# A change to a kernel

A Trainium2 kernel in raw Bass. Each change is traced through the code before it is run; then its result is given, and at the end why.

## The inputs

From the reference program:

~~~python
D_MODEL = 1024
BATCH = 1
SEQ = 256
DEPTH = 1
CTX_LEN = 256
GRID_W = 64
HEAD_DIM = 64
GQA_HEADS = 8
GQA_KV_HEADS = 2
GQA_GROUP = GQA_HEADS // GQA_KV_HEADS
DIFF_HEADS = 4
DIFF_V_DIM = 2 * HEAD_DIM
MIX_WIDTH = GQA_HEADS * HEAD_DIM + DIFF_HEADS * DIFF_V_DIM
A_Q_COLS = GQA_HEADS * HEAD_DIM
A_KV_COLS = GQA_KV_HEADS * HEAD_DIM
B_QK_COLS = DIFF_HEADS * 2 * HEAD_DIM
B_V_COLS = DIFF_HEADS * DIFF_V_DIM
QKV_COLS = A_Q_COLS + 2 * A_KV_COLS + 2 * B_QK_COLS + B_V_COLS
Q_BLOCK = 128
ROPE_THETA = 10000.0
N_EXPERTS = 32
TOP_K = 4
D_FF = D_MODEL
SWIGLU_ALPHA = 1.702
SWIGLU_LIMIT = 7.0
EXPERT_BLOCK = 128
N_MOD = 6
EPS = 1e-6
DEPTH_2 = 2
N_MIXERS = 2
N_RET = (DEPTH_2 + 1) // 2
N_S5 = DEPTH_2 // 2
RET_HEADS = 4
RET_DK = D_MODEL // RET_HEADS
RET_DV = 2 * RET_DK
RET_QK = RET_HEADS * RET_DK
RET_V = RET_HEADS * RET_DV
RET_PROJ = 2 * RET_QK + 2 * RET_V
RET_CHUNK = 128
ROPE_BASE = 10000.0
S5_GROUP = 16
S5_GROUPS = D_MODEL // S5_GROUP
S5_STATE = 64
def setup_inputs(seed=0):
    out = dict(first_inputs(seed))
    for name, value in second_inputs(seed + 1).items():
        if name != "x":
            out[name + "_2"] = value
    return out
def setup_inputs(seed=0):
    import zlib
    import numpy as np
    out = dict(_drawn_inputs(seed))
    spreads = {}
    factors = {'g_attn': 3.538,
     'gqa_q_norm': 8.0,
     'gqa_k_norm': 8.0,
     'b_router': 3.978,
     'b_in': 8.0,
     'b_out': 8.0,
     's5_lam_re_2': 64.0,
     's5_log_dt_2': 16.211,
     's5_b_re_2': 25.743,
     's5_b_im_2': 24.979,
     's5_c_re_2': 23.706,
     's5_c_im_2': 28.024,
     'ffn_conv_b_2': 5.172,
     'final_norm_g_2': 7.944,
     'diff_subln': 3.825,
     's5_lam_im_2': 5.839}
    for name, (base, spread) in spreads.items():
        noise = np.random.default_rng([zlib.crc32(name.encode()), seed]).standard_normal(out[name].shape)
        drawn = base * np.exp(spread * noise) if base else spread * noise
        out[name] = __import__('jax').numpy.asarray(drawn.astype(out[name].dtype))
    for name, factor in factors.items():
        out[name] = (out[name] * factor).astype(out[name].dtype)
    return out
~~~

## The kernel

This version passes the check below. Parts that the changes do not touch are left out, as marked.

~~~python
from contextlib import ExitStack
import numpy as np
import concourse.bass as bass
from concourse import mybir
F32 = mybir.dt.float32
I32 = mybir.dt.int32
U32 = mybir.dt.uint32
ALU = mybir.AluOpType
ACT = mybir.ActivationFunctionType
AX_X = mybir.AxisListType.X
P = 128
T = 256
# ... lines 13 to 61 left out
BANK = 512
# ... lines 63 to 102 left out
    n_freq = HD // 4
    inv = (np.float32(10000.0) ** (-np.arange(n_freq, dtype=np.float32) / n_freq)).astype(np.float32)
    t = np.arange(T)
    place = np.where((p[:, None] % HD) < 32, t[None] // 64, t[None] % 64).astype(np.float32)
    ang = (place * inv[p % 16][:, None]).astype(np.float32).astype(np.float64)
    put("rope_cos", np.cos(ang))
    put("rope_sin", np.sin(ang))
    put("before", p[:, None] < p[None, :])
    put("pick", p[:, None] % 32 == np.arange(8)[None])
    put("slots", np.broadcast_to(np.arange(-LEAD, (BLOCKS + 1) * CAP), (P, LEAD + (BLOCKS + 1) * CAP)))
    put("experts", np.broadcast_to(np.arange(E), (P, E)))
    put("fold", p[:, None] % CAP == np.arange(CAP)[None])
    half = P
    put("inv_freq", np.float32(10000.0) ** (-np.arange(half, dtype=np.float32) / half))
    put("in_mask", np.stack([(p // GROUP) % 2 == g for g in range(2)], 1))
    put("state_mask", np.stack([p // STATE == g for g in range(2)], 1))
    put("eps", np.full((P, 1), EPS))
    lag = t[None, None, :] - (p[:, None, None] + P * np.arange(2)[None, :, None])
    decay = np.zeros((P, RET_HEADS, 2, T))
    for h in range(RET_HEADS):
        log_gamma = np.log1p(-2.0 ** (-5.0 - h))
        decay[:, h] = np.where(lag >= 0, np.exp(log_gamma * np.maximum(lag, 0)), 0.0) / 16.0
    put("decay", decay)
    return c
ROPES_AFTER = [(2, 3), (5, 6, 7), (8, 0, 4, 1), ()]
STEPS = 16
STEP_SLABS = [1, 1] + [0, 1] * 5 + [0, 0] * 2
BIAS_STEP = 13
MOD_KEYS = ([("ada", s) for s in range(12)] + [("ada2", 0, s) for s in range(12)]
            + [("ada2", 1, s) for s in (0, 1, 2, 3, 4, 5, 10, 11, 6, 7, 8, 9)])
MOD_NUMBER = {key: n for n, key in enumerate(MOD_KEYS)}
# ... lines 134 to 141 stand in the diff
    group = next(g for g, end in enumerate(GROUP_END) if n < end)
    return group, n - (GROUP_END[group - 1] if group else 0)
def attention_slabs():
    keys = iter(MOD_KEYS[12:19])
    steps = [[next(keys) for _ in range(n)] for n in STEP_SLABS]
    assert next(keys, None) is None
    return steps
ATT_SLABS = attention_slabs()
def values_of(i):
    return ("oa", i) if i < 4 else ("ob", i - 4)
def groups_ending(keys):
    return [group_of(key)[0] for key in keys if MOD_NUMBER[key] + 1 in GROUP_END]
def retention_steps():
    steps = [("rs", 0), ("sums", 7), ("rs", 1)]
    for h in range(RET_HEADS):
        steps += [("ro", h, 0), ("ro", h, 1)]
        if h:
            steps += [("rvar", h - 1)]
        if h + 2 < RET_HEADS:
            steps += [("rs", h + 2)]
    return steps + [("cols", 7), ("rout", 0), ("rvar", RET_HEADS - 1), ("rout", 1)]
RET_STEPS = retention_steps()
def plan():
    chunks, slabs, bank, use = {}, {}, {}, {}
    uses = [0] * 6
    turn = {"among": (0, 1, 2, 3), "next": 0}
    def take_turns(*banks):
        turn.update(among=banks, next=0)
    def chunk(*keys):
        for k in keys:
            assert k not in chunks
# ... lines 173 to 182 left out
    for key in MOD_KEYS[:4]:
# ... lines 184 to 188 left out
    for key in SUMMED[:2]:
        slab(key, 0)
    slab("qb", 2)
    for key in SUMMED[2:4]:
        slab(key, 0)
    slab("kb", 4)
    for key in SUMMED[4:SUMMED_1]:
# ... lines 196 to 201 left out
    ended = [2]
    for t in range(STEPS):
        for group in ended:
            chunk(("cols", group))
        for key in ATT_SLABS[t]:
            slab(key, 0)
        ended = groups_ending(ATT_SLABS[t])
        if t == BIAS_STEP:
            chunk(("bias", 0))
        if t % 2 == 0 and t:
            chunk(values_of(t // 2 - 1))
    chunk(values_of(STEPS // 2 - 1))
    take_turns(0, 1, 2, 3)
    for key in GAP_KEYS[:2]:
        slab(key, 0)
    slab("wo0", 2)
    slab("wo1", 2)
    for key in GAP_KEYS[2:]:
        slab(key, 0)
    chunk(("norm", 2), ("router", 0), ("htok", 0), ("htok", 1), ("logits", 0), ("htok", 2), ("htok", 3))
    take_turns(3, 2)
    chunk(("pos", 0), ("gates", 0), ("cols", 5))
    take_turns(0, 1, 2, 3)
    before_loop = len(slabs)
    chunk(("norm", 3))
    for key in MOD_KEYS[24:26]:
        slab(key, 0)
    slab(("rq", 0), 2)
    chunk(("cols", 6))
    slab(("rq", 1), 2)
    for s in range(2):
        slab(("rk", s), 2)
    for s in range(4):
        slab(("rv", s), 2)
        for key in SUMMED[SUMMED_1 + 2 * s:SUMMED_1 + 2 * s + 2]:
            slab(key, 0)
    for s in range(4):
        slab(("rg", s), 2)
    for step in RET_STEPS:
        if step[0] not in ("rout", "sums"):
            chunk(step)
    for s in range(4):
        slab(("rout", s), 0 if s < EARLY_ROUT else 1)
    def ffn(layer):
        if layer == 0:
            slab(MOD_KEYS[32], 0)
        chunk(("norm", 5 + 2 * layer))
        if layer == 0:
            for key in MOD_KEYS[33:]:
                slab(key, 0)
        for s in range(11):
            slab(("up", layer, s), 2)
            if layer == 0 and s == 0:
                chunk(("cols", 8))
        for s in range(8):
            slab(("down", layer, s), 1)
    ffn(0)
    chunk(("norm", 6))
    for s in range(2):
        slab(("s5in", s), 2)
    chunk(*(("s5y", part) for part in range(S5_PARTS)))
    y_banks = [bank[("s5y", part)] for part in range(S5_PARTS)]
    take_turns(y_banks[0], 4, 5, y_banks[1])
    for s in range(2):
        slab(("glu", s), 2)
    take_turns(y_banks[2], y_banks[3], y_banks[0], y_banks[1])
    for s in range(2, 4):
        slab(("glu", s), 2)
    ffn(1)
# ... lines 271 to 280 left out
def places():
# ... lines 282 to 291 left out
    for key in SLAB_KEYS[SLABS_1:]:
        if key == ("up", 0, 2):
            for n in range(4):
                held.append((queue.pop(0)[0], SLABS[("s5in", 1)] + (2 if n < 2 else 4)))
# ... lines 296 to 300 left out
        queue.append((at, key))
# ... lines 302 to 312 left out
def transformer_blocks_kernel(nc, small, const, xT, cT, pos, w_ada, w_qkv, w_o, w_router, w_in,
# ... lines 314 to 316 left out
    with ctx:
# ... lines 318 to 335 left out
        psum = ctx.enter_context(nc.psum_tensor("psum", [P, 8, BANK], F32))
# ... lines 337 to 362 left out
        rope_t = cut(2, BANK)
# ... lines 364 to 370 left out
        mod_sums = [a.rearrange("p (s n) -> p s n", n=BANK)
# ... lines 372 to 380 left out
        h_cat = cut(4, BANK)
# ... lines 382 to 407 left out
        held_c = cut(KD * P)
        pairwise = y_slot[:, 0:SORTED * SORTED].rearrange("p (a b) -> p a b", b=SORTED)
        key_of, rank_of, is_hot = (cum[:, SORTED * n:SORTED * n + SORTED] for n in range(3))
        is_cold, place_of, order_f = (flat(flags)[:, SORTED * n:SORTED * n + SORTED] for n in range(3))
        def tanh_of(n, width):
            return h_cat[:, TURNS[n], :].rearrange("p (k n) -> p k n", n=P)[:, :, 0:width]
        sums_of = b_out_sb.rearrange("p (k n) -> p k n", n=P)
        norm_eps, norm_half = tiny[:, 204:205], tiny[:, 205:206]
        count = tiny[:, 400:432]
        gate_sum = tiny[:, 434:438]
        at = KD * T + TT * D + KD * T + KD * P
        early_w = arena[:, at:at + SLAB].rearrange("p (a b) -> p a b", a=UP_TILES)
        held_w = [[(0, 0, flat(h_moe)), (1, 0, flat(sq))],
                  [(0, 0, held_a), (1, 0, held_b), (1, 1024, held_c)],
                  [(0, 0, con("decay")), (1, 0, b_out_sb), (1, 1024, flat(rstd))]]
        cut = Carve()
        h2 = cut(KD, T)
        after_h2 = cut.at
        rq = cut(8, T)
        rk = cut(8, T)
        rv = cut(TT, 2048)
        rg = cut(16, T)
        cos2_at = cut.at
        cos2 = cut(T)
        sin2 = cut(T)
        rot = cut(2, 2 * T)
        rs_of = [flat(sq[:, 4 + 2 * n:6 + 2 * n, :]) for n in range(2)]
        ro = cut(4, T)
        turned_rows = [flat(rg[:, 0:2, :]), rot[:, 0, :], con("decay")[:, 0:BANK]]
        ret_sums = arena[:, cos2_at:cos2_at + 2 * T].rearrange("p (a b) -> p a b", b=T)
        v_mean = tiny[:, 460:476]
# ... lines 439 to 444 stand in the diff
        conv = after_decay[:, 0:4 * T].rearrange("p (a b) -> p a b", b=2 * T)
        conv_t = after_decay[:, 4 * T:8 * T].rearrange("p (a b) -> p a b", b=2 * T)
        cut = Carve(after_val)
        cos_t = cut(S5_PAIRS, S5_CHUNKS)
        sin_t = cut(S5_PAIRS, S5_CHUNKS)
        s5_k = cut(S5_PAIRS, P)
        b_turned = cut(2, S5_PAIRS, GROUP)
        state_1 = flat(b_turned.rearrange("p c u i -> p c (u i)")).rearrange("p (c u t) -> p c u t", c=2, t=S5_CHUNKS)
        b_powers = [a.rearrange("p (c u n) -> p c u n", c=2, n=P) for a in (flat(s5_k), ring[:, HELD[2], :])]
        inputs5 = flat(cos_t)
        b_in5 = inputs5[:, 0:1024].rearrange("p (a b c) -> p a b c", a=2, b=8)
        c_in5 = inputs5[:, 1024:2048].rearrange("p (a b c) -> p a b c", a=2, b=S5_PAIRS)
        c_f = [flat(sin_t)[:, 1024 * n:1024 * n + 1024].rearrange("p (a b c) -> p a b c", a=2, b=S5_PAIRS)
               for n in range(2)]
        cut = Carve(after_h2)
        u5 = cut(KD, T)
        gl = cut(KD, T)
        state_0 = cut(2, PART, S5_CHUNKS)
        assert cut.at <= after_val
        y5 = h2
        u_lag = flat(u5).rearrange("p (u t) -> p u t", t=S5_CHUNKS)
        y_lag = flat(gl).rearrange("p (u t) -> p u t", t=S5_CHUNKS)
        held = [ring[:, at, :] for at in HELD]
        assert HELD[1] == HELD[0] + 1 and HELD[3] == HELD[2] + 1
        s5_g = flat(ring[:, HELD[0]:HELD[0] + 2, :]).rearrange("p (u c n) -> p u c n", u=S5_PAIRS, c=2)
        s5_c_pow = flat(ring[:, HELD[2]:HELD[2] + 2, :]).rearrange("p (u c n) -> p u c n", u=S5_PAIRS, c=2)
        at = CONST["rope_perm"][0]
        assert CONST["fold"][0] - at >= 1024
        spare = consts[:, at:at + 1024]
        c_t = [spare[:, 512 * n:512 * n + 512].rearrange("p (a b) -> p a b", b=GROUP) for n in range(2)]
        b_block = after_decay.rearrange("p (c u n) -> p c u n", c=2, n=32)
        tab_t, tab_u = spare[:, 0:BANK], spare[:, BANK:2 * BANK]
        in_frame = spare.rearrange("p (c u t) -> p c u t", c=2, t=S5_CHUNKS)
        scanned = after_decay[:, 0:1024].rearrange("p (c u t) -> p c u t", c=2, t=S5_CHUNKS)
# ... lines 479 to 483 left out
        unit = tiny[:, 500:539]
# ... lines 485 to 508 left out
        mod_summed = sem("modulation_summed_over_tiles")
        rows_used = sem("modulation_rows_used")
# ... lines 511 to 621 left out
        def source(key):
            kind, s = (key, 0) if isinstance(key, str) else (key[0], key[-1])
            if kind == "ada" and s < FIRST_ROWS:
                return w_ada[T * s:T * s + T, 0:4 * BANK].rearrange("(k p) n -> p k n", p=P)
            if kind == "ada":
                return cols(w_ada, BANK * s, BANK * s + BANK)
            if kind == "ada2":
                return cols(w_ada2[key[1]], BANK * s, BANK * s + BANK)
            if kind in QKV_COLS:
                return cols(w_qkv, *QKV_COLS[kind])
            if kind in ("wo0", "wo1"):
                n = int(kind[2])
                return cols(w_o, BANK * n, BANK * n + BANK)
            if kind in ("rq", "rk", "rv", "rg"):
                n = {"rq": 0, "rk": 2, "rv": 4, "rg": 8}[kind] + s
                return cols(w_ret, BANK * n, BANK * n + BANK)
            if kind == "rout":
                return w_rout[s]
            if kind == "up":
                return cols(w_up[key[1]], BANK * s, BANK * s + BANK)
            if kind == "down":
                return w_down[key[1], s]
            if kind == "s5in":
                return cols(w_s5in, BANK * s, BANK * s + BANK)
            assert kind == "glu"
            return cols(w_glu, BANK * s, BANK * s + BANK)
# ... lines 648 to 673 left out
        def slab_left(eng, key):
            if key in SUMMED:
                eng.wait_ge(mod_summed, SUMMED.index(key) + 1)
            elif key in MOD_NUMBER:
                eng.wait_ge(rows_used, MOD_NUMBER[key] + 1)
# ... lines 679 to 683 left out
        for t in range(STEPS):
            for a in range(2):
                j = (t - 8) // 2
                MAPS.append((t // 2, HD * a, 0, t % 2) if t < 8 else (4 + j, HD * a, 1 + j, t % 2))
# ... lines 688 to 721 left out
        def summed_in(n):
            return mod_sums[n // 2][:, n % 2, :]
        def rows_copy(group):
            return max(group, 1)
        def rows_of(group):
            return rows[:, (group + 1) % 2, :] if group < 6 else turned_rows[group - 6]
# ... lines 728 to 824 left out
        def _(pe):
# ... lines 826 to 836 left out
            def features(key, rhs, per_chunk, k_tiles=KD, m_tiles=4, first=None, within=None):
                arrived(key)
                w = slab(key)
                for m in range(m_tiles):
# ... lines 841 to 845 left out
                    width = BANK // per_chunk
# ... lines 847 to 859 left out
                    for k in range(KD):
                        ins = nc.tensor.matmul(bank((key, first_chunk + t))[:, 0:width], lhs(k, t),
                                               w[:, k, at:at + width], start=(k == 0), stop=(k == KD - 1))
                    end(ins)
            def norm(i):
                begin(("norm", i))
                tiles = {0: (0,), 1: range(KD)}.get(i, (0, KD - 2, KD - 1))
                if i != 1:
                    pe.wait_ge(squares_summed, summed(i))
                for k in tiles:
                    pe.wait_ge(squares_ready, squares(i, k))
                    ins = nc.tensor.matmul(half(("norm", i), 0), con("ones"), sq[:, k, :],
                                           start=(k == tiles[0]), stop=(k == tiles[-1]))
                end(ins)
            def h_tiles(i):
                return lambda k: pe.wait_ge(h_ready, H_BASE[i] + k + 1)
            def modulation_rows(key):
                group, s = group_of(key)
                last = MOD_NUMBER[key] + 1 == GROUP_END[group]
                b = ROWS_BANK[group]
                arrived(key)
                w = slab(key)
                if group == 0:
                    for n in range(2):
                        k = 2 * s + n
                        for c in range(4):
                            ins = nc.tensor.matmul(psum[32 * c:32 * c + 32, b, :], cond32[:, k, 6 - 2 * c:38 - 2 * c],
                                                   w[:, n, BANK * c:BANK * c + BANK], start=(k == 0), stop=(k == KD - 1))
                    ins.then_inc(rows_used, 1)
                    return
                for k in range(KD):
# ... lines 891 to 897 stand in the diff
                for n in range(n1 - n0):
                    q = n % 4
# ... lines 900 to 905 stand in the diff
                pe.wait_ge(rows_copied, rows_copy(group))
                for m in range(4):
                    ins = nc.tensor.matmul(bank(key)[:, 8 * m:8 * m + 8], rows_of(group)[:, m * P:m * P + P],
                                           con("pick"), start=True, stop=True)
                end(ins)
            def keep_busy(n):
                for _ in range(n):
                    nc.tensor.matmul(psum[:, 5, 0:T], con("ident"), consts[:, 0:T], start=True, stop=True)
            pe.wait_ge(const_in, 16)
            norm(1)
            pe.wait_ge(cond_ready, 2)
            for key in MOD_KEYS[:4]:
                modulation_rows(key)
                keep_busy({1: 6, 2: 6, 3: 1}.get(key[1], 0))
            modulation_cols(0)
            keep_busy(2)
            features("qa", lambda k: h_all[:, k, T:N_KEYS], 2, first=h_tiles(1), within=lambda: norm(0))
            pe.wait_ge(h_ready, 16)
            arrived("kva")
            w = slab("kva")
            begin(("kva", 0))
            for k in range(KD):
                ins = nc.tensor.matmul(bank(("kva", 0)), w[:, k, 0:P], h_all[:, k, :],
                                       start=(k == 0), stop=(k == KD - 1))
            end(ins)
            begin(("kva", 1))
            for t in range(KEY_TILES):
                for k in range(KD):
                    ins = nc.tensor.matmul(bank(("kva", 1))[:, t * P:t * P + P],
                                           h_all[:, k, t * P:t * P + P], w[:, k, P:2 * P],
                                           start=(k == 0), stop=(k == KD - 1))
# ... lines 937 to 946 left out
            for t in range(KEY_TILES):
                if t == KEY_TILES - 1:
                    summed_rows(2, 0, SUMMED_1)
# ... lines 950 to 1017 left out
            def modulations(t, ended):
                for group in ended:
                    modulation_cols(group)
                for key in ATT_SLABS[t]:
                    modulation_rows(key)
# ... lines 1023 to 1074 left out
            for key in GAP_KEYS[:2]:
                modulation_rows(key)
# ... lines 1077 to 1081 left out
            for key in GAP_KEYS[2:4]:
                modulation_rows(key)
# ... lines 1084 to 1105 left out
            modulation_rows(GAP_KEYS[4])
# ... lines 1107 to 1109 left out
            nc.tensor.matmul(b[:, 0:E], con("before"), mask[:, 0, :], start=True, stop=True)
            nc.tensor.matmul(b[:, E:2 * E], con("ones"), mask[:, 0, :], start=True, stop=False)
            nc.tensor.matmul(b[:, E:2 * E], con("before"), mask[:, 1, :], start=False, stop=True)
# ... lines 1113 to 1143 left out
            def experts(s, halves, i, full, tile, first=False, wide=False, last=False):
# ... lines 1145 to 1148 left out
                def rows(j, act, k_tiles, n_slabs, banks, j0):
                    for e in range(halves):
                        full(halves * j + e)
                    last = j - j0 == n_slabs - 1
                    order = [(kk, p) for kk in range(k_tiles) for p in banks]
                    if last or halves == 1:
                        order.sort(key=lambda t: banks.index(t[1]))
                    for kk, p in order:
                        k = k_tiles * (j - j0) + kk
                        for n, size, e in tiles:
                            at = n if halves == 2 else CAP * (k % 2)
                            w = tile(halves * j + e, k_tiles, kk, BANK * (p - min(banks)))
                            ins = nc.tensor.matmul(psum[at:at + size, p, :], act[:, k, n:n + size],
                                                   w, start=(k < 3 - halves), stop=(k >= KD - 3 + halves))
                        if last and kk == k_tiles - 1:
                            ins.then_inc(s.product_ready, 1)
                    if not last:
# ... lines 1166 to 1196 left out
                if halves == 2 and not last:
                    gather(s, 2, i + 2)
                if last:
# ... lines 1200 to 1212 left out
            def tile_in_ring(j, k_tiles, kk, n0):
                return in_rows(slot_at(MOE_0 + j), k_tiles)[:, kk, n0:n0 + BANK]
# ... lines 1215 to 1220 left out
            def first_tile(j, k_tiles, kk, n0):
                if j == 2:
                    return early_w[:, kk, n0:n0 + BANK]
                return in_rows(slot_at(SLABS_1 + j if j < 2 else MOE_0 + j), k_tiles)[:, kk, n0:n0 + BANK]
# ... lines 1225 to 1236 left out
            def pair_tile(i):
                def tile(j, k_tiles, kk, n0):
                    if (i, j) not in HELD_SLABS:
                        return tile_in_ring(j, k_tiles, kk, n0)
                    for tile_k, at, w in held_w[HELD_SLABS.index((i, j))]:
                        if tile_k == kk and at <= n0 < at + w.shape[1]:
                            return w[:, n0 - at:n0 - at + BANK]
# ... lines 1244 to 1255 left out
            experts(moe, 2, PAIRS - 1, loop_full(PAIRS - 1), tile_in_ring, last=True)
# ... lines 1257 to 1260 left out
            begin(("norm", 3))
            for k in range(KD):
                pe.wait_ge(squares_ready, squares(3, k))
                ins = nc.tensor.matmul(half(("norm", 3), 0), sums_of[:, k, :], sq[:, k, :], start=(k == 0),
                                       stop=(k == KD - 1))
            end(ins)
            for key in MOD_KEYS[24:26]:
                modulation_rows(key)
            features(("rq", 0), lambda k: h2[:, k, :], 2, first=h_tiles(3))
            modulation_cols(6)
            features(("rq", 1), lambda k: h2[:, k, :], 2)
            for s in range(2):
                features(("rk", s), lambda k: h2[:, k, :], 2)
            for s in range(4):
                arrived(("rv", s))
                tokens(("rv", s), lambda k, t: h2[:, k, t * P:t * P + P], TT, BANK)
            for s in range(4):
                features(("rg", s), lambda k: h2[:, k, :], 2)
            pe.wait_ge(ret_qk, 8)
            def rout_tiles(s, k0, k1):
                w = slab(("rout", s))
                for k in range(k0, k1):
                    for m in range(2):
                        ins = nc.tensor.matmul(psum[:, 6 + s, T * m:T * m + T], w[:, k, m * P:m * P + P], rg[:, k, :],
                                               start=(k == 0 and m == 0), stop=(k == 15 and m == 1))
                return ins
            for step in RET_STEPS:
                kind, h = step[0], step[1]
                if kind == "rout":
                    arrived(step)
                    for k in (0, 4, 8):
                        pe.wait_ge(ret_done, k // 4 + 1)
# ... lines 1293 to 1299 stand in the diff
                    continue
                begin(step)
                if kind == "rs":
                    for m in range(TT):
                        for j in range(2):
                            ins = nc.tensor.matmul(half(step, m)[:, m * P:T], rk[:, 2 * h + j, m * P:m * P + P],
                                                   rq[:, 2 * h + j, m * P:T], start=(j == 0), stop=(j == 1))
                elif kind == "ro":
                    c = step[2]
                    if c == 0:
                        pe.wait_ge(ret_s, h + 1)
                        if h == 0:
                            pe.wait_ge(v_centered, 8)
                    for m in range(2):
                        for t in range(TT):
                            at = h * 512 + (2 * c + m) * P
                            ins = nc.tensor.matmul(half(step, m)[:, t * P:T], rv[:, t, at:at + P],
                                                   rs_of[h % 2][:, t * T + t * P:t * T + T],
                                                   start=(t == 0), stop=(t == 1))
                else:
                    pe.wait_ge(ret_sq_summed, h + 1)
                    ins = nc.tensor.matmul(half(step, 0), con("ones"), ret_sums[:, 0, :], start=True, stop=True)
                end(ins)
            pe.wait_ge(ret_done, RET_HEADS)
            for s in range(EARLY_ROUT):
                rout_tiles(s, 12, 16).then_inc(rout_ready, 1)
            for s in range(EARLY_ROUT, 4):
                features(("rout", s), lambda k: rg[:, k, :], 2, k_tiles=16, m_tiles=2)
            def turn_b():
                pe.wait_ge(s5_b_in, 32)
                ident = con("ident").rearrange("p (q g i) -> p q g i", g=2, i=GROUP)
                for c in range(2):
                    for j in range(8):
                        for g in range(2):
                            ins = nc.tensor.matmul(psum[STATE * g:STATE * g + STATE, 4 + c, 64 * j:64 * j + 64],
                                                   b_in5[:, c, j, :], ident[:, :, g, :], start=True, stop=True)
                ins.then_inc(s5_b_turned, 1)
            def turn_g(part):
                pe.wait_ge(s5_b_powers, part // 2 + 1)
                pe.wait_ge(s5_g_copied, part)
                for u in range(PART):
                    for c in range(2):
                        at = (2 * u + c) * P
                        ins = nc.tensor.transpose(flat(psum[:, 4:8, :])[:, at:at + P],
                                                  b_powers[part // 2][:, c, PART * (part % 2) + u, :], con("ident"))
                ins.then_inc(s5_g_turned, 1)
            def sum_k():
                pe.wait_ge(s5_c_powers, 1)
                pe.wait_ge(s5_g_copied, 4)
                for j in range(8):
                    for c in range(2):
                        for q in range(4):
                            ins = nc.tensor.matmul(psum[32 * q:32 * q + 32, 4 + j // 4, P * (j % 4):P * (j % 4) + P],
                                                   b_block[:, c, 4 * j + q, :], s5_c_pow[:, 4 * j + q, c, :],
                                                   start=(c == 0), stop=(c == 1))
                ins.then_inc(s5_k_summed, 1)
            def ffn(layer):
                if layer == 0:
                    pe.wait_ge(rout_added, 1)
                    modulation_rows(MOD_KEYS[32])
                if layer:
                    copied(pe, (("glu", 1), 0))
                    keep_busy(6)
                norm(5 + 2 * layer)
                if layer:
# ... lines 1365 to 1376 stand in the diff
                for s in range(8):
                    features(("down", layer, s), lambda k: val[:, k, :], 1, k_tiles=KF, m_tiles=1,
                             first=(lambda k: pe.wait_ge(act_ready, 11 * layer + k // 2 + 1)) if s == 0 else None)
            ffn(0)
            norm(6)
            sum_k()
            def chunk_inputs(part):
                copied(pe, (("s5in", part // 2), part % 2))
                if part == 0:
                    pe.wait_ge(s5_u_copied, 1)
                if part < 2:
                    pe.wait_ge(s5_k_copied, 1)
                else:
                    pe.wait_ge(s5_v_read, part - 1)
                b = 4 + 2 * (part % 2)
                for u in range(PART):
                    for c in range(2):
                        at = (PART * c + u) * S5_CHUNKS
                        ins = nc.tensor.matmul(flat(psum[:, b:b + 2, :])[:, at:at + S5_CHUNKS],
                                               s5_g[:, PART * part + u, c, :], u_lag[:, PART * part + u, :],
                                               start=True, stop=True)
                ins.then_inc(s5_v, 1)
            def chunk_outputs(part):
                key = ("s5y", part)
                if part < S5_PARTS - 1:
                    begin(key)
                if part == 0:
                    pe.wait_ge(s5_k_ready, 1)
                pe.wait_ge(s5_state, part + 1)
                for n in range(PART):
                    u = PART * part + n
# ... lines 1408 to 1471 left out
        def _(act):
# ... lines 1473 to 1526 left out
            def copy_rows(group):
                if group == 2:
                    act.wait_ge(q_normed, 3)
                elif group == 3:
                    act.wait_ge(q_ready, 9)
                elif group < 6 and group:
                    read_ready(act, ("cols", group - 2))
                act.wait_ge(rows_used, GROUP_END[group])
                nc.scalar.activation(rows_of(group), psum[:, ROWS_BANK[group], :], ACT.Copy).then_inc(rows_copied, 1)
# ... lines 1536 to 1552 left out
            def copy(key, out, width=BANK, scale=1.0):
# ... lines 1554 to 1572 left out
            for i in range(4):
                if i == 3:
                    copy_rows(2)
                copy(("vb", i), v_all[:, i, P:P + BANK])
# ... lines 1577 to 1600 left out
            for t in range(STEPS):
# ... lines 1602 to 1607 left out
                for group in groups_ending(ATT_SLABS[t]):
                    copy_rows(group)
# ... lines 1610 to 1625 left out
            for c in range(4):
# ... lines 1627 to 1631 left out
                h_rows = h_tok[:, c // 2, BANK * (c % 2):BANK * (c % 2) + BANK]
# ... lines 1633 to 1646 left out
            def experts(s, halves, i, last=False):
# ... lines 1648 to 1659 left out
                if halves == 2 and not last:
# ... lines 1661 to 1663 left out
                for c in range(2):
                    act.wait_ge(s.product_ready, i * 6 + (4 + c + 1))
                    copy_bank(s, y_slot[:, BANK * c:BANK * c + BANK], psum[:, 4 + c, :], s.y_copied)
# ... lines 1667 to 1671 left out
            experts(moe, 2, PAIRS - 1, last=True)
# ... lines 1673 to 1687 left out
            for s in range(4):
                for t in range(TT):
                    key, n = (("rv", s), t), 2 * s + t
                    v_of_head = rv[:, t, BANK * s:BANK * s + BANK]
# ... lines 1692 to 1694 left out
                    own.link(nc.scalar.activation(v_mean[:, 8 + n:9 + n], v_mean[:, n:n + 1], ACT.Copy,
                                                  scale=-1.0 / BANK))
# ... lines 1697 to 1844 left out
        def _(dve):
# ... lines 1846 to 1887 left out
            def sum_modulation(n0, n1):
                for n in range(n0, n1):
                    key, out = SUMMED[n], summed_in(n)
                    dve.wait_ge(ring_full[SLOT[key]], FULL[key])
                    w = slab(key)
                    c = cond32[:, :, 6:7] if n < SUMMED_1 else cond32_2[:, :, 7:8]
                    own.link(V.tensor_scalar(out, w[:, 0, :], c[:, 0, :], None, ALU.mult))
                    for k in range(1, KD):
                        ins = V.scalar_tensor_tensor(out=out, in0=w[:, k, :], scalar=c[:, k, :], in1=out,
                                                     op0=ALU.mult, op1=ALU.add)
                        if k < KD - 1:
                            own.link(ins)
                    ins.then_inc(mod_summed, 1)
            def modulation(group):
                key = ("cols", group)
                read_ready(dve, key)
                at = 16 * (group % 3)
                if group == 2:
# ... lines 1906 to 1909 left out
                elif group == 0:
# ... lines 1911 to 1914 left out
                else:
                    layer, pieces = {3: (0, [(0, 4, 0)]), 4: (0, [(0, 3, 16)]), 5: (0, [(0, 5, 28)]),
                                     6: (1, [(0, 2, 0)]), 7: (1, [(0, 4, 8), (4, 6, 40)]), 8: (1, [(0, 4, 24)])}[group]
# ... lines 1918 to 1942 left out
            own.mark(V.memset(unit[:, 0:7], 0.0))
            own.mark(V.memset(unit[:, 8:39], 0.0))
            own.link(V.memset(unit[:, 7:8], 1.0))
            dve.wait_ge(normed_ready, 8)
            sum_modulation(0, SUMMED_1)
# ... lines 1948 to 1997 left out
            for t in range(STEPS):
# ... lines 1999 to 2003 left out
                for group in ended:
                    modulation(group)
                ended = groups_ending(ATT_SLABS[t])
            for group in range(2, 5):
                copied(dve, ("cols", group))
# ... lines 2009 to 2025 left out
            def add_to_x(key, m0, gate_col, n=2, last=None):
# ... lines 2027 to 2315 left out
            sum_modulation(SUMMED_1, SUMMED_1 + 2)
# ... lines 2317 to 2320 left out
            sum_modulation(SUMMED_1 + 2, SUMMED_1 + 4)
            dve.wait_ge(s5_exp, 4)
            own.mark(V.tensor_tensor(row(6), row(1), row(4), ALU.mult))
            own.link(V.tensor_tensor(row(7), row(1), row(5), ALU.mult))
            own.mark(V.tensor_scalar(row(10), row(6), -1.0, None, ALU.add))
            own.mark(V.tensor_tensor(row(11), re, re, ALU.mult))
            own.link(V.tensor_tensor(row(12), im, im, ALU.mult))
            own.link(V.tensor_tensor(row(11), row(11), row(12), ALU.add))
            own.link(V.reciprocal(row(11), row(11)))
            own.mark(V.tensor_tensor(row(12), row(10), re, ALU.mult))
            own.link(V.tensor_tensor(row(13), row(7), im, ALU.mult))
            own.link(V.tensor_tensor(row(12), row(12), row(13), ALU.add))
            own.link(V.tensor_tensor(row(8), row(12), row(11), ALU.mult))
            own.mark(V.tensor_tensor(row(12), row(7), re, ALU.mult))
            own.link(V.tensor_tensor(row(13), row(10), im, ALU.mult))
            own.link(V.tensor_tensor(row(12), row(12), row(13), ALU.subtract))
            own.link(V.tensor_tensor(row(9), row(12), row(11), ALU.mult))
            for n in range(2):
                x_r, x_i = powers(n + 1)
                own.mark(V.tensor_tensor(row(0), x_r, row(6), ALU.mult))
                own.mark(V.tensor_tensor(pow_t, x_i, row(7), ALU.mult))
                own.mark(V.tensor_tensor(powers(n + 2)[1], x_r, row(7), ALU.mult))
                own.link(V.tensor_tensor(pow_u, x_i, row(6), ALU.mult))
                own.mark(V.tensor_tensor(powers(n + 2)[0], row(0), pow_t, ALU.subtract))
                own.link(V.tensor_tensor(powers(n + 2)[1], powers(n + 2)[1], pow_u, ALU.add))
            x_r, x_i = powers(2)
            own.mark(V.tensor_tensor(row(0), x_r, x_r, ALU.mult))
            own.mark(V.tensor_tensor(pow_t, x_i, x_i, ALU.mult))
            own.link(V.tensor_tensor(pow_u, x_r, x_i, ALU.mult))
            own.mark(V.tensor_tensor(powers(4)[0], row(0), pow_t, ALU.subtract))
            own.link(V.tensor_tensor(powers(4)[1], pow_u, pow_u, ALU.add))
# ... lines 2352 to 2358 stand in the diff
                    key = (("rg", s), c)
                    dve.wait_ge(ret_tanh, n + 1)
                    ins = V.scalar_tensor_tensor(out=rg[:, 2 * n:2 * n + 2, :].rearrange("p a b -> p (a b)"),
                                                 in0=rot[:, n % 2, :], scalar=1.0, in1=bank(key),
                                                 op0=ALU.add, op1=ALU.mult)
                    read_done(ins, key)
                    copied(dve, key)
                    V.memset(tiny[:, 499:500], 0.0).then_inc(ret_gate, 1)
            dve.wait_ge(decay_in, 16)
            for step in RET_STEPS:
                kind, h = step[0], step[1]
                key = step
                if kind == "cols":
                    modulation(h)
                    copied(dve, key)
                    dve.wait_ge(dve_step, own.n)
                    V.tensor_scalar(aff[:, 5, :], mod2[:, 1, 8:16], 1.0, None, ALU.add).then_inc(affine_ready, 1)
                elif kind == "rs":
                    read_ready(dve, key)
                    if h >= 2:
                        read_ready(dve, ("ro", h - 2, 1))
                    rs = rs_of[h % 2]
                    mask_h = con("decay")[:, 2 * T * h:2 * T * h + 2 * T]
                    own.mark(V.tensor_tensor(rs[:, 0:T], half(key, 0), mask_h[:, 0:T], ALU.mult))
                    read_done(V.tensor_tensor(rs[:, T + P:2 * T], half(key, 1)[:, P:T], mask_h[:, T + P:2 * T],
                                              ALU.mult), key)
                    copied(dve, key)
                    dve.wait_ge(dve_step, own.n)
                    dve.sem_inc(ret_s, 1)
                elif kind == "ro":
                    c = step[2]
# ... lines 2390 to 2392 left out
                    g = flat(rg[:, 4 * h + 2 * c:4 * h + 2 * c + 2, :])
                    read_done(V.scalar_tensor_tensor(out=g, in0=bank(key), scalar=0.5, in1=g, op0=ALU.mult,
                                                     op1=ALU.mult), key)
                elif kind == "rvar":
                    read_ready(dve, key)
                    y = rstd[:, 3 * (h % 2), :]
                    read_done(refine(half(key, 0), y, rstd[:, 1, :], rstd[:, 2, :], 512, ret_guess, h + 1), key)
                    copied(dve, key)
                    copied(dve, ("ro", h, 0))
                    copied(dve, ("ro", h, 1))
                    g = rg[:, 4 * h:4 * h + 4, :]
                    V.tensor_tensor(g, g, over_tiles(y, 4), ALU.mult).then_inc(ret_done, 1)
                    dve.wait_ge(ret_done, h + 1)
            for s in range(EARLY_ROUT):
                dve.wait_ge(rout_ready, s + 1)
                for m in range(2):
                    k = 2 * s + m
                    ins = V.scalar_tensor_tensor(out=x[:, k, :], in0=psum[:, 6 + s, T * m:T * m + T],
                                                 scalar=mod2[:, 0, 16 + k:17 + k], in1=x[:, k, :],
                                                 op0=ALU.mult, op1=ALU.add)
                    if m == 0:
                        own.mark(ins)
                ins.then_inc(rout_added, 1)
            keys = [(("rout", s), 0) for s in range(EARLY_ROUT, 4)]
            for s, key in enumerate(keys):
                if s == 1:
                    add_squares(5)
                add_to_x(key, 2 * (EARLY_ROUT + s), mod2[:, 0, 16:24])
            dve.wait_ge(dve_step, own.n)
            dve.wait_ge(rout_added, EARLY_ROUT)
            x_complete(keys)
# ... lines 2424 to 2429 stand in the diff
                w = sml("conv_w").rearrange("p (l c k) -> p l c k", l=2, c=3)[:, layer]
                for m in range(11):
                    n = m + 11
                    key = (("up", layer, n // 2), n % 2)
                    dve.wait_ge(conv_start, 22 * layer + 2 * m + 2)
                    ps = two(bank(key))
                    cv = two(conv[:, m % 2, :])
                    for lag in (1, 2):
                        for a in range(2):
                            k = 2 * m + a
                            ins = V.scalar_tensor_tensor(out=cv[:, a, lag:T], in0=ps[:, a, 0:T - lag],
                                                         scalar=w[:, 2 - lag, k:k + 1], in1=cv[:, a, lag:T],
                                                         op0=ALU.mult, op1=ALU.add)
                            if lag == 2 and a == 1:
                                read_done(ins, key)
                            else:
                                own.mark(ins)
                        if lag == 1:
                            dve.wait_ge(dve_step, own.n)
                    dve.wait_ge(dve_step, own.n)
                    copied(dve, key)
                    V.memset(tiny[:, 499:500], 0.0).then_inc(conv_ready, 1)
                    if m >= 1:
                        finish(layer, m - 1)
                finish(layer, 10)
                keys = [(("down", layer, s), 0) for s in range(8)]
                for s, key in enumerate(keys):
                    if s == 6:
                        add_squares(6 + 2 * layer)
                    add_to_x(key, s, mod2[:, layer, 40:48], n=1)
                x_complete(keys)
# ... lines 2461 to 2557 left out
        def _(pool):
# ... lines 2559 to 2621 left out
            for n in range(2):
                if n == 1:
                    pool.wait_ge(rows_used, len(MOD_KEYS))
# ... lines 2625 to 2660 left out
            while n < S5_CHUNKS:
                square(column(cos_t, n), column(sin_t, n), column(cos_t, n // 2), column(sin_t, n // 2))
                w = n - 1
                pairs = min(S5_PAIRS, BANK // n)
# ... lines 2665 to 2707 left out
def kernel(**inputs):
# ... lines 2709 to 2758 left out
    for name, v in arrays.items():
        v = lay(v)
        feed[f"in_{name}_dram"] = v
        args.append(nc.dram_tensor(f"in_{name}_dram", v.shape, mybir.dt.from_np(v.dtype), kind="ExternalInput").ap())
# ... lines 2763 to 2766 left out
~~~

## The check

Each version is built for the chip and then run in the instruction-level simulator with its race detector on. The run must end, and the outputs must be finite and agree with the reference within bounds. A version can fail by a data race, a semaphore race, a deadlock, NaN or inf, wrong values, a read of memory that it has not written, or a refusal by the build. The simulator fills memory that was never written with NaN and refuses most reads of bytes that still belong to an earlier tile.

## Change 1, to the kernel above

~~~diff
--- before.py
+++ after.py
@@ -134,8 +134,9 @@
 GROUP_END = [4, 8, 12, 16, 19, 24, 26, 32, 36]
 ROWS_BANK = [4, None, 7, 0, 1, 7, 5, 4, 6]
 GAP_KEYS = MOD_KEYS[19:24]
-SUMMED = MOD_KEYS[4:12] + MOD_KEYS[26:32]
+SUMMED = MOD_KEYS[4:12] + MOD_KEYS[26:32] + MOD_KEYS[34:36]
 SUMMED_1 = 8
+SUMMED_2 = 14
 FIRST_ROWS = 4
 def group_of(key):
     n = MOD_NUMBER[key]
@@ -439,6 +440,7 @@
         spare = consts[:, CONST["rope_perm"][0]:CONST["rope_perm"][0] + 1024]
         mod_sums += [a.rearrange("p (s n) -> p s n", n=BANK) for a in (flat(sq[:, 0:4, :]), spare, flat(ro))]
         after_decay = con("decay")
+        mod_sums.append(after_decay[:, 4 * T:8 * T].rearrange("p (s n) -> p s n", n=BANK))
         cut = Carve(after_h2)
         val = cut(KF, T)
         after_val = cut.at
@@ -891,7 +893,8 @@
                     q = k % 4
                     at = cond32[:, k, 6 - 2 * s:38 - 2 * s] if key[0] == "ada" else cond32_2[:, k, 7 - s:39 - s]
                     ins = nc.tensor.matmul(psum[32 * q:32 * q + 32, b, :], at, w[:, k, :],
-                                           start=(s == 0 and k < 4), stop=(last and k >= 4))
+                                           start=(s == 0 and k < 4),
+                                           stop=(k >= 4 and (last or key == MOD_KEYS[33] and q >= 2)))
                 ins.then_inc(rows_used, 1)
             def summed_rows(group, n0, n1):
                 pe.wait_ge(mod_summed, n1)
@@ -900,6 +903,12 @@
                     nc.tensor.matmul(psum[32 * q:32 * q + 32, ROWS_BANK[group], :], unit[:, 7 - n:39 - n],
                                      summed_in(n0 + n), start=(n < 4), stop=(n + 4 >= n1 - n0)
                                      ).then_inc(rows_used, 1)
+            def last_rows(group):
+                pe.wait_ge(mod_summed, len(SUMMED))
+                for n in (2, 3):
+                    q = n - 2
+                    nc.tensor.matmul(psum[32 * q:32 * q + 32, ROWS_BANK[group], :], unit[:, 7 - n:39 - n],
+                                     summed_in(SUMMED_2 + q), start=False, stop=True).then_inc(rows_used, 1)
             def modulation_cols(group):
                 key = ("cols", group)
                 begin(key)
@@ -1293,7 +1302,7 @@
                         rout_tiles(h, k, k + 4)
                     continue
                 if kind == "sums":
-                    summed_rows(7, SUMMED_1, len(SUMMED))
+                    summed_rows(7, SUMMED_1, SUMMED_2)
                     continue
                 if kind == "cols":
                     modulation_cols(step[1])
@@ -1365,12 +1374,12 @@
                     keep_busy(8)
                 if layer == 0:
                     turn_b()
-                    for key in MOD_KEYS[33:]:
-                        modulation_rows(key)
+                    modulation_rows(MOD_KEYS[33])
                 for s in range(11):
                     features(("up", layer, s), lambda k: h2[:, k, :], 2,
                              first=h_tiles(5 + 2 * layer) if s == 0 else None)
                     if layer == 0 and s == 0:
+                        last_rows(8)
                         modulation_cols(8)
                     if layer == 0 and 4 <= s < 8:
                         turn_g(s - 4)
@@ -2352,7 +2361,7 @@
             own.link(V.tensor_tensor(row(0), row(1), row(1), ALU.mult))
             own.link(V.tensor_tensor(row(0), row(0), row(0), ALU.mult))
             V.memset(tiny[:, 639:640], 0.0).then_inc(s5_ab, 1)
-            sum_modulation(SUMMED_1 + 4, len(SUMMED))
+            sum_modulation(SUMMED_1 + 4, SUMMED_2)
             for s in range(4):
                 for c in range(2):
                     n = 2 * s + c
@@ -2424,6 +2433,7 @@
             def ffn(layer):
                 norm(5 + 2 * layer)
                 if layer == 0:
+                    sum_modulation(SUMMED_2, len(SUMMED))
                     modulation(8)
                     copied(dve, ("cols", 8))
                     V.tensor_scalar(aff[:, 6, :], mod2[:, 1, 32:40], 1.0, None, ALU.add).then_inc(affine_ready, 1)
~~~

### Trace

1. The hunks, in order.
- `SUMMED` gains `MOD_KEYS[34:36]` (length 16); `SUMMED_2 = 14`. This also changes `slab_left` for keys 34 and 35, from `rows_used` to `mod_summed`.
- `mod_sums` gains a view of `after_decay[:, 4 * T:8 * T]`, elements 1024:2048 of `con("decay")`.
- `modulation_rows`: `stop` is also set for key 33 when `k >= 4` and `q >= 2`; bank `ROWS_BANK[8]` = 6.
- New `last_rows(group)`: waits on `mod_summed` 16; two matmuls into bank 6, quadrants 0 and 1; increments `rows_used` twice.
- `summed_rows(7, 8, 14)` and `sum_modulation(12, 14)`: 14 equals the old `len(SUMMED)`.
- PE `ffn(0)`: only key 33 goes through `modulation_rows`; `last_rows(8)` precedes `modulation_cols(8)`.
- DVE `ffn(0)`: `sum_modulation(14, 16)` after `norm(5)`.

2. Does the new buffer index resolve? The `mod_sums +=` line supplies three views for n = 8..13, so entries 4, 5, 6. The appended view is entry 7. `summed_in(14)` = `mod_sums[7][:, 0, :]` is decay 1024:1536, and `summed_in(15)` is decay 1536:2048. The `decay` constant holds 4 × 2 × 256 = 2048 elements per partition, so both lie inside it. The first `tensor_scalar` of `sum_modulation` writes `out` whole before the accumulating steps read it.

3. Is the right condition column used? In `modulation_rows`, `cond32_2[:, k, 7 - s:39 - s]` puts column 7 on output row s. The DVE uses `cond32_2[:, :, 7:8]` for n ≥ 8. Keys 34 and 35 have s = 34 − 32 = 2 and 3. `last_rows` takes `unit[:, 5:37]` for n = 2, with the ones column 7 on row 2, and `unit[:, 4:36]` for n = 3, on row 3. They go to partitions 0:32 and 32:64. `con("pick")` selects `p % 32`, so `modulation_cols` adds the quadrants together. The rows land where the old matmuls put them.

4. Do the accumulation flags in bank 6 hold? Key 32 (s = 0): k = 0..3 start quadrants 0..3, and k = 4..7 accumulate. Key 33: no start; k = 6, 7 (q = 2, 3) stop; k = 4, 5 do not, because `last` is false. `last_rows` accumulates with `start=False` and stops quadrants 0 and 1. The Trainium skill, PSUM — Partial Sum Buffer, states that a first matmul clears the written bits only for its own bank and quadrants. Between key 32 and `last_rows`, `turn_b` writes banks 4 and 5 and `keep_busy` bank 5. The chunks after `take_turns(0, 1, 2, 3)` rotate over banks 0 to 3. No printed line clears bank 6, so each quadrant gets one start and one stop.

5. Semaphore counts. `rows_used`: 33 after key 32, 34 after key 33, then 35 and 36 from `last_rows`. `copy_rows(8)` waits for `GROUP_END[8]` = 36 and the Pool wait is `len(MOD_KEYS)` = 36, both reached by the last matmul. `mod_summed` has one incrementing engine: 14 before, then 15 and 16. `slab_left` waits for 15 for key 34 and 16 for key 35, which match. `plan()` visits `SUMMED` only up to index 8 + 2·3 + 2 = 16 exclusive at s = 3.

6. That bound needs working out. The loop is `for key in SUMMED[SUMMED_1 + 2 * s:SUMMED_1 + 2 * s + 2]: slab(key, 0)` with s in `range(4)`.
- s = 0 gives 8:10, s = 1 gives 10:12, s = 2 gives 12:14, s = 3 gives 14:16.
- With the old length 14, the s = 3 slice was empty.
- With length 16 it yields keys 34 and 35, so `slab(key, 0)` is called for them right after `("rv", 3)`.
- The diff leaves `plan()` alone, and its `ffn(0)` still runs `for key in MOD_KEYS[33:]: slab(key, 0)`. Keys 34 and 35 are therefore registered twice.

7. What does the double registration do? The body of `slab` in `plan()` (lines 173 to 182) and most of `places()` are left out.
- `slabs` is a dict: `before_loop = len(slabs)` counts it, and `SLABS[("s5in", 1)] + 2` uses its value as a position. A repeated key does not add an entry.
- The slab calls pass 0 chunks, so the printed `assert k not in chunks` is not touched.
- A dict keeps a key at its first insertion. `SLAB_KEYS` is sliced as an ordered list in `places()`; if it follows `slabs`, keys 34 and 35 come directly after `("rv", 3)`, ahead of `("rg", 0..3)`, `("rout", 0..3)`, key 32, key 33 and the `up` slabs.

8. Follow that order through the ring. `places()` keeps a `queue` of `(at, key)` with `append` and `pop(0)`, so places are reused oldest first, and `slab_left` gates the reuse.
- The place of key 34 is released at `mod_summed` ≥ 15.
- The DVE raises it to 15 only inside `ffn(0)`, after `norm(5)`.
- `norm(5)` follows `add_to_x` over the `rout` keys and `x_complete(keys)`, so it needs all four `rg` slabs and all four `rout` slabs loaded and consumed.
- These eight slabs now stand behind keys 34 and 35 in the load order. The slab that inherits the place of key 34 is N positions later, where N is the number of places in the queue.
- `places()` takes four places out of the queue at `("up", 0, 2)` and the ring keeps running, so N ≥ 5. The ring size itself is left out.
- After key 34 come key 35, rg0..3 (positions 2 to 5), rout0..3 (6 to 9) and key 32 (10). For N from 5 to 9, the inheriting slab is rg3 or a `rout` slab.
- A slab is 8 × 512 fp32 = 16 KiB per partition. Ten places would take 160 KiB of the 224 KiB partition, beside `h2`, `rq`, `rk`, `rv` and `rg` at 8 + 8 + 8 + 16 + 16 = 56 KiB, with `consts` and `x` still to add. So N ≤ 9.
- The cycle: the load waits for `mod_summed` 15, the DVE waits for `rout` results, and the PE waits in `arrived` for the load.

9. Remaining places. The DVE writes decay 1024:2048 after its own `rs` reads of the masks for h = 2 and 3, which `dve.wait_ge(dve_step, own.n)` closes. `turned_rows[2]` is decay 0:512, which is disjoint. `conv_t` covers the same bytes as the new sums, but its writers follow `conv_start`, which comes after `up` chunks later in PE order than `last_rows`. The DVE's `modulation(8)` also waits on `("cols", 8)` first. The scalar pointer and both SBUF inputs start at partition 0, so the operands are legal.

10. Weighing. Indices, flags and counts of the new code agree. The fault is the slice in `plan()` that grew with `SUMMED`: keys 34 and 35 enter the slab order before `rg` and `rout`, while they are released only after those slabs are used. That wait cycle holds on every schedule and arises before any new matmul runs. An unprinted assertion in `slab` could stop the build earlier, but no printed line shows one. The expected first failure is a deadlock.

Verdict before the run: it deadlocks (chance of passing: 7 in 100).

### Result

The version deadlocked.

~~~text
DeadlockException: Deadlock detected!
simulate(): machine quiescent with 14 timeline(s) still parked — deadlock:
  Core 0: DVE waits for PE, PE waits for SP, SP waits for DVE.
  The program has branches, so an instruction said to be still to come may never run.
  Core 0: DVE is stuck at I-8523 (EventSemaphore, just before kernel.py:1859): acc_ready (Sem119) is 94 and must be >= 95. PE I-3321 (Matmult, kernel.py:1330) would add 1, but comes 26 instructions after I-3292, where PE is stuck; 8
~~~

## Trying a fix

Steps 6 to 8 found this. DVE lacks `acc_ready` 95; line 1330 is the `rvar` matmul. PE's stop 26 instructions earlier is likely `("rout", 0)`. SP waiting for DVE fits `mod_summed` 15. The slice in `plan()` must end at `SUMMED_2`. The message is cut.

~~~diff
--- before.py
+++ after.py
@@ -235,5 +235,5 @@
     for s in range(4):
         slab(("rv", s), 2)
-        for key in SUMMED[SUMMED_1 + 2 * s:SUMMED_1 + 2 * s + 2]:
+        for key in SUMMED[SUMMED_1 + 2 * s:min(SUMMED_1 + 2 * s + 2, SUMMED_2)]:
             slab(key, 0)
     for s in range(4):
~~~

At s = 3 the slice is 14:14, so keys 34 and 35 enter the order once, after key 33 in `ffn(0)`. All `rg` and `rout` slabs then load ahead of them. `rows_used` 36 now comes after the first `up` slab. A left-out ACT or Pool wait for it ahead of work that `norm(5)` needs would deadlock again. The counts and the buffer otherwise agree, so passing is likelier than not. Chance of passing: 77 in 100.

The patched version passed the check.

The run passed, so the order with keys 34 and 35 entering once, in `ffn(0)`, completes in the simulator; the patched version was not run on a chip. The patch cures the fault, adds no wait and keeps both keys summed by the DVE. The forecast guessed at left-out ACT or Pool waits ahead of `norm(5)`; no deadlock from one appeared. That PE stopped in `("rout", 0)` stays likely, not confirmed. No other printed slice of `SUMMED` needs mending.

## Why change 1 failed

The rule comes from `slab_left`: the place of a `SUMMED` key is held until `mod_summed` reaches its index plus one, so neither the slab that reuses that place nor one loaded after that slab may be one that this sum depends on; the slabs between need no such release. Before the change the s = 3 slice lay past the end of the list and was empty, so no key entered there.

The waits are the kernel's own semaphores, so a chip would hang too (not run); the Trainium skill, Debugging Trainium Hangs, names unsatisfiable semaphore waits as a cause of hangs.

The trace in hindsight. Step 6 decided it, with step 8 closing the cycle. Step 5 says `plan()` visits `SUMMED` "only up to index 8 + 2·3 + 2 = 16 exclusive" as if harmless; the number is right and step 6 acts on it. Three details are false, and none changes the verdict. Step 1 says only key 33 goes through `modulation_rows` in PE `ffn(0)`, but key 32 does too. Step 4 has `keep_busy` writing bank 5 between key 32 and `last_rows`, but both calls in `ffn` stand under `if layer:` and do not run in layer 0. Step 8 has the DVE waiting for `rout` results, but it stopped earlier, in the retention steps. Step 7 rested on the left-out `slab` body and `SLAB_KEYS`; the deadlock shows that no assertion stopped the build and fits the early order. Step 8 inferred N from 5 to 9 without the ring size; a stop at the first `rout` slab would make it likely 6 (not confirmed). Step 9 assumed the unprinted writers of `conv_t`; the patched version passes the simulator with them.

To carry over. When a key list such as `SUMMED` is lengthened, every slice and `len()` of it in untouched code has to be recomputed, especially slices that were empty past the old end. For each key that moves in the load order, check that the release of its ring place does not depend on the slab that reuses that place or on any slab loaded after that one.
